# A change to a kernel

A Trainium2 kernel in raw Bass. Each change is traced through the code before it is run; then its result is given, and at the end why.

## The inputs

From the reference program:

~~~python
D_MODEL = 1024
BATCH = 1
SEQ = 1024
DEPTH = 2
CTX_LEN = 256
GRID_W = 64
HEAD_DIM = 64
GROUP_W = D_MODEL // 4
N_FOURIER_HEADS = GROUP_W // HEAD_DIM
N_Q_HEADS = GROUP_W // HEAD_DIM
N_KV_HEADS = 2
Q_PER_KV = N_Q_HEADS // N_KV_HEADS
KV_W = N_KV_HEADS * HEAD_DIM
WINDOW = 128
ATTN_BLOCK = 128
POOL_WINDOWS = (2, 4, 8, 16)
POOL_CH = GROUP_W // len(POOL_WINDOWS)
N_SGU_HEADS = 4
SGU_HEAD = GROUP_W // N_SGU_HEADS
SGU_CHUNK = 128
N_EXPERT_GROUPS = 4
EXPERTS_PER_GROUP = 8
N_EXPERTS = N_EXPERT_GROUPS * EXPERTS_PER_GROUP
TOP_K_FINE = 2
D_EXPERT = D_MODEL // 2
MOE_BLOCK = 128
ROPE_BASE = 10000.0
LN_EPS = 1e-6
NEG_INF = -1e30
RES_ALPHA = (2 * DEPTH) ** 0.25
INIT_BETA = (8 * DEPTH) ** -0.25
COL_FOURIER = 0
COL_Q = COL_FOURIER + GROUP_W
COL_K = COL_Q + N_Q_HEADS * HEAD_DIM
COL_V = COL_K + KV_W
COL_POOL = COL_V + KV_W
COL_U = COL_POOL + GROUP_W
COL_G = COL_U + GROUP_W
D_IN = COL_G + GROUP_W
kernel_name = 'hybrid_parallel_heads_flow_backbone'
def setup_inputs(seed: int = 0) -> dict:
    key = jax.random.key(seed)
    ks = jax.random.split(key, 24)
    f32 = jnp.float32
    L, D = DEPTH, D_MODEL
    def nrm(k, shape, fan_in, gain=1.0):
        return jax.random.normal(k, shape, f32) * (gain * fan_in ** -0.5)
    def std(k, shape, s=1.0):
        return jax.random.normal(k, shape, f32) * s
    return {
        'x': std(ks[0], (BATCH, SEQ, D)),
        'c': std(ks[1], (BATCH, D)),
        'ctx': std(ks[2], (BATCH, CTX_LEN, D)),
        'c_ctx': std(ks[3], (D,)),
        'w_ada': nrm(ks[4], (L, D, 6 * D), D, 0.5),
        'b_ada': std(ks[5], (L, 6 * D), 0.02),
        'w_in': nrm(ks[6], (L, D, D_IN), D),
        'w_fourier': nrm(ks[7], (L, GROUP_W, GROUP_W), GROUP_W),
        'attn_sink': std(ks[8], (L, N_Q_HEADS)),
        'w_pool': nrm(ks[9], (L, len(POOL_WINDOWS), POOL_CH, POOL_CH), POOL_CH),
        'pool_scale': 1.0 + std(ks[10], (L, GROUP_W), 0.1),
        'w_sgu': nrm(ks[11], (L, N_SGU_HEADS, SGU_CHUNK, SGU_CHUNK), SGU_CHUNK),
        'b_sgu': 1.0 + std(ks[12], (L, N_SGU_HEADS, SGU_CHUNK), 0.1),
        'w_out': nrm(ks[13], (L, D, D), D, INIT_BETA),
        'ln1_g': 1.0 + std(ks[14], (L, D), 0.1),
        'ln1_b': std(ks[15], (L, D), 0.02),
        'w_router_group': nrm(ks[16], (L, D, N_EXPERT_GROUPS), D),
        'w_router_expert': nrm(ks[17], (L, D, N_EXPERT_GROUPS, EXPERTS_PER_GROUP), D),
        'w_exp_gate': nrm(ks[18], (L, N_EXPERTS, D, D_EXPERT), D),
        'w_exp_up': nrm(ks[19], (L, N_EXPERTS, D, D_EXPERT), D),
        'w_exp_down': nrm(ks[20], (L, N_EXPERTS, D_EXPERT, D), D_EXPERT, INIT_BETA),
        'ln2_g': 1.0 + std(ks[21], (L, D), 0.1),
        'ln2_b': std(ks[22], (L, D), 0.02),
    }
def setup_inputs(seed=0):
    import zlib
    import numpy as np
    out = dict(_drawn_inputs(seed))
    spreads = {}
    factors = {'ctx': 8.0,
     'c_ctx': 4.513,
     'b_ada': 5.105,
     'attn_sink': 52.038,
     'pool_scale': 7.255,
     'b_sgu': 8.0}
    for name, (base, spread) in spreads.items():
        noise = np.random.default_rng([zlib.crc32(name.encode()), seed]).standard_normal(out[name].shape)
        drawn = base * np.exp(spread * noise) if base else spread * noise
        out[name] = jnp.asarray(drawn.astype(out[name].dtype))
    for name, factor in factors.items():
        out[name] = (out[name] * factor).astype(out[name].dtype)
    return out
~~~

## The kernel

This version passes the check below. Parts that the changes do not touch are left out, as marked.

~~~python
from contextlib import ExitStack
import numpy as np
import concourse.bass as bass
from concourse import mybir
F32 = mybir.dt.float32
I32 = mybir.dt.int32
ALU = mybir.AluOpType
ACT = mybir.ActivationFunctionType
AX = mybir.AxisListType.X
P = 128
D = 1024
KT = D // P
DEPTH = 2
SEQ, CTX = 1024, 256
LT, CT = SEQ // P, CTX // P
NT = LT + CT
HD = 64
NH, NKV = 4, 2
GW = D // 4
# ... lines 20 to 22 left out
JT = DE // P
# ... lines 24 to 29 left out
SCALE = float(HD) ** -0.5
# ... lines 31 to 36 left out
K_ID, K_TRI, K_ONE, K_ROT, K_CD, K_SD = (i * P for i in range(6))
# ... lines 38 to 45 left out
K_NEG = K_EPS + 1
K_KV = K_NEG + 1
K_N = K_KV + NKV
def constant_tables():
# ... lines 50 to 65 left out
    before = np.where(r[None, :] >= r[:, None], 0, NEG)
    after = np.where(r[None, :] <= r[:, None], 0, NEG)
# ... lines 68 to 88 left out
    def dft(n):
        R = n // P
# ... lines 91 to 100 left out
class Steps:
    def __init__(self, sem):
        self.sem, self.n, self.base = sem, 0, 0
# ... lines 104 to 106 left out
    def at(self):
        return self.base + self.n
    def enter(self, i, per):
        self.base, self.start, self.per = i * per, self.n, per
    def leave(self, times):
        assert self.n - self.start == self.per, (self.n - self.start, self.per)
        self.base, self.n = 0, self.start + times * self.per
def loop(nc, eng, start, end):
    return nc.Fori(start, end, 1, engines=bass.OrderedEngineSet([eng.engine]), hint_back_edge=True)
# ... lines 116 to 121 left out
def at_tile(t, width=P, base=0):
    return bass.ds(t * width + base, width) if not isinstance(t, int) else slice(base + t * width, base + (t + 1) * width)
# ... lines 124 to 129 left out
    def sem(name):
        taken.append(nc.alloc_semaphore(name + suffix))
        return taken[-1]
# ... lines 133 to 156 left out
def modulation(nc, g):
    a = g.a
    NC = 6 * D // 512
    with ExitStack() as ctx:
        sb = lambda n, s, dt=F32: ctx.enter_context(nc.sbuf_tensor(n, s, dt))
        sem = semaphores(nc, ctx, "")
# ... lines 163 to 166 left out
        row = sb("ada_row", [2, DEPTH, 6 * D])
        ps = [ctx.enter_context(nc.psum_tensor(f"ada_ps{i}", [P, 512], F32)) for i in range(NW)]
# ... lines 169 to 173 left out
        with nc.Block() as block:
# ... lines 175 to 203 left out
            def _(pe):
                pe.nop().then_inc(w_used, NW)
                pe.wait_ge(silu_done, 1)
                with loop(nc, pe, 0, CHUNKS // NW) as i:
                    for c in range(NW):
                        pe.wait_ge(w_in[c], i * 16 + 16)
                        pe.wait_ge(ps_free, i * NW + c + 1)
                        for k in range(KT):
                            for j in range(4):
                                mm = nc.tensor.matmul(ps[c][32 * j:32 * j + 2, 0:P], act_c[:, k, :],
# ... lines 214 to 248 left out
def gather_experts(nc, pool, g, t, q, idx, ya, yb, landed, copied, waited):
# ... lines 250 to 253 left out
    pool.indirect_dma_start(yb[q][:, :], None, g.y[:, :], bass.IndirectOffsetOnAxis(ap=idx[q][:, 1:2], axis=0)).then_inc(landed[q], 16)
def project(nc, g, m, l):
    a = g.a
    with ExitStack() as ctx:
        sb = lambda n, s, dt=F32: ctx.enter_context(nc.sbuf_tensor(f"{n}_{l}", s, dt))
        sem = semaphores(nc, ctx, f"_proj{l}")
        psum = lambda n, s: ctx.enter_context(nc.psum_tensor(f"{n}_{l}", s, F32))
# ... lines 261 to 282 left out
        if l:
            landed = [sem(f"y_landed{i}") for i in range(2)]
            copied, used = sem("idx_copied"), sem("y_used")
# ... lines 286 to 288 left out
        def tiles(eng, body, steps=None, per=0):
# ... lines 290 to 298 left out
        with nc.Block() as block:
            @block.sync
            def _(sp):
# ... lines 302 to 304 left out
                if l:
                    g2_of = lambda s: g.mods[l - 1, s:s + 1, 5 * D:6 * D].to_broadcast([P, D])
                    sp.dma_start(g2[:, 0, :], g2_of(0)).then_inc(vec_ld, 16)
                    for j, n in enumerate(("ln2_g", "ln2_b")):
                        sp.dma_start(ln2[:, j, :], a[n][l - 1:l, :].to_broadcast([P, D])).then_inc(vec_ld, 16)
# ... lines 310 to 315 left out
                else:
                    sp.dma_start(g.x[:, 2:LT, :], a["x"][0, 2 * P:, :].rearrange("(t p) d -> p t d", p=P)).then_inc(x_ld, 16)
                    sp.dma_start(g.x[:, LT:NT, :], a["ctx"][0].rearrange("(t p) d -> p t d", p=P)).then_inc(x_ld, 16)
# ... lines 319 to 324 left out
            def _(pool):
# ... lines 326 to 333 left out
                for lo in (0, P + SEQ):
                    nc.gpsimd.memset(m.kT[:, lo:lo + P], 0.0).then_inc(zero, 1)
# ... lines 336 to 354 left out
            def _(v):
                s = Steps(v_step)
                def normalise(t, q):
                    if not l and not (isinstance(t, int) and t < 2):
                        v.wait_ge(x_ld, 32)
                    if l:
# ... lines 361 to 367 left out
                        v.wait_ge(s.sem, s.at())
# ... lines 369 to 376 left out
                def step(t, q):
# ... lines 378 to 385 left out
                    if kv_only(t):
                        nc.vector.tensor_copy(m.kcT[:, at_tile(t, P, -LT * P)], C[:, 2, :]).then_inc(c_free, 1)
                    else:
                        nc.vector.tensor_copy(m.qT[:, :, at_tile(t)], C[:, 0:2, :])
                        nc.vector.tensor_copy(kdst[0][:, at_tile(t, P, kdst[1])], C[:, 2, :])
                        nc.vector.tensor_copy(m.pT[:, 0, at_tile(t, P, pdst)], C[:, 3, :]).then_inc(c_free, 1)
                        v.wait_ge(d_done, t + 1)
                        nc.vector.tensor_copy(m.pT[:, 1, at_tile(t, P, pdst)], Dk[:, :]).then_inc(d_free, 1)
# ... lines 394 to 403 left out
            def _(act):
                def modulate(t, q):
                    act.wait_ge(turned, t + 1)
                    for k in range(4):
                        i = nc.scalar.activation(hT[q][:, k, :], T[:, k, :], ACT.Identity,
                                                 bias=g.cols[:, l, stream(t), 0, k:k + 1], scale=g.cols[:, l, stream(t), 1, k:k + 1])
                    i.then_inc(mod_a, 1)
                def step(t, q):
# ... lines 412 to 420 left out
                    nc.scalar.activation(m.v[:, bass.ds(t + vb, 1), :].rearrange("p a c -> p (a c)"), B[:, GW:GW + P], ACT.Copy).then_inc(b_free, 1)
# ... lines 422 to 466 left out
def transform(nc, g, m, l):
    a = g.a
    ctx_out = l < DEPTH - 1
    R, RC = SEQ // P, CTX // P
    with ExitStack() as ctx:
        sb = lambda n, s, dt=F32: ctx.enter_context(nc.sbuf_tensor(f"{n}_{l}", s, dt))
        sem = semaphores(nc, ctx, f"_trans{l}")
        psum = lambda n, s: ctx.enter_context(nc.psum_tensor(f"{n}_{l}", s, F32))
# ... lines 475 to 483 left out
        X = sb("spectrumT", [P, 2, 2, NT * P])
# ... lines 485 to 487 left out
        M = [psum(f"mix_ps{i}", [P, 512]) for i in range(4)]
# ... lines 489 to 503 left out
        with nc.Block() as block:
            @block.sync
            def _(sp):
# ... lines 507 to 512 left out
                for w in range(4):
                    o = w % 2 * HD
                    sp.dma_start(wp[o:o + HD, w // 2, o:o + HD], a["w_pool"][l, w]).then_inc(pool_in, 16)
# ... lines 516 to 523 left out
            def _(v):
# ... lines 525 to 535 left out
                v.wait_ge(s.sem, s.at())
# ... lines 537 to 542 left out
                v.wait_ge(s.sem, s.at())
# ... lines 544 to 548 left out
                v.wait_ge(s.sem, s.at())
                if ctx_out:
                    nc.vector.tensor_tensor(zc[:, 1, :], m.a[:, LT, :], m.a[:, LT + 1, :], ALU.subtract).then_inc(z_done, 1)
                    nc.vector.tensor_tensor(zc[:, 0, :], m.a[:, LT, :], m.a[:, LT + 1, :], ALU.add).then_inc(z_done, 1)
# ... lines 553 to 567 left out
                v.wait_ge(s.sem, s.at())
                halves(B, A, 6, 6, (1, 1), upper, 0)
                halves(B, A, 6, 6, (1, 1), every, 1)
                v.wait_ge(s.sem, s.at())
                halves(A, B, 4, 4, (2, 2), every, 1)
                v.wait_ge(s.sem, s.at())
                halves(B, A, 0, 0, (4, 4), upper, 1)
                v.wait_ge(s.sem, s.at())
# ... lines 576 to 584 left out
                v.wait_ge(s.sem, s.at())
# ... lines 586 to 590 left out
                v.wait_ge(s.sem, s.at())
# ... lines 592 to 595 left out
                for i, (t, n) in enumerate(RUNS):
                    v.wait_ge(rot_mm, i + 1)
                    if i:
                        v.wait_ge(s.sem, s.at())
# ... lines 600 to 605 left out
            @block.scalar
            def _(act):
                for i, (st, k1, h) in enumerate(jobs):
                    act.wait_ge(dft_mm, i + 1)
                    dst = X[:, h, :, k1:SEQ:R] if st == 0 else X[:, h, :, SEQ + k1:SEQ + CTX:RC]
                    nc.scalar.activation(dst, Dp[i % 4][:, 0:2 * P].rearrange("p (c n) -> p c n", c=2), ACT.Copy).then_inc(dft_out, 1)
                act.wait_ge(pool_in, 80)
                for i, (t, (c0, n)) in enumerate([(t, sp_) for t in range(2) for sp_ in spans]):
                    act.wait_ge(pl_mm, i + 1)
                    o = c0 + (PAD if c0 < SEQ else 3 * PAD)
                    nc.scalar.activation(m.pT[:, t, o:o + n], Dp[i % 4][:, 0:n], ACT.Copy, scale=psc[:, t:t + 1]).then_inc(pl_out, 1)
# ... lines 617 to 619 left out
            @block.tensor
            def _(pe):
                pe.wait_ge(wf_in, 16)
                for h in range(2):
                    for c in range(2):
                        mm = nc.tensor.matmul(M[h][:, c * GW:(c + 1) * GW], g.k[:, (K_CD, K_SD)[c]:(K_CD, K_SD)[c] + P], wf[:, h, :],
                                              start=True, stop=True)
                mm.then_inc(wc_mm, 1)
# ... lines 628 to 636 left out
                for i, (st, k1, h) in enumerate(jobs):
# ... lines 638 to 640 left out
                    if st:
                        mm = nc.tensor.matmul(o, zc[:, k1, h * P:(h + 1) * P], dftc[:, k1, :], start=True, stop=True)
                    else:
                        parts = PARTS[k1]
                        for j, zi in enumerate(parts):
                            mm = nc.tensor.matmul(o, z[:, zi, h * P:(h + 1) * P], dft[:, k1, 2 * P * j:2 * P * (j + 1)],
                                                  start=j == 0, stop=j == len(parts) - 1)
                    mm.then_inc(dft_mm, 1)
# ... lines 649 to 659 left out
                for i, (h, (c0, n)) in enumerate([(h, sp_) for h in range(2) for sp_ in spans]):
                    if i >= 2:
                        pe.wait_ge(four_out, i - 1)
                    for j in range(4):
# ... lines 664 to 670 stand in the diff
    BW = 3 * P
    KW = BW + CTX
    with ExitStack() as ctx:
        sb = lambda n, s, dt=F32: ctx.enter_context(nc.sbuf_tensor(f"{n}_{l}", s, dt))
        sem = semaphores(nc, ctx, f"_att{l}")
        psum = lambda n, s: ctx.enter_context(nc.psum_tensor(f"{n}_{l}", s, F32))
        wo = sb("w_out", [P, KT, D])
        wr = sb("w_router", [P, KT, NR])
        ws = sb("w_sguT", [P, NH, P])
# ... lines 680 to 686 stand in the diff
        mx, mx2, den = sb("max_local", [P, 2]), sb("max_ctx", [P, 2]), sb("denominator", [P, NH])
        os = sb("heads_tok", [P, 2, GW])
        ys = [sb(f"mixT{i}", [P, KT, P]) for i in range(2)]
# ... lines 690 to 696 stand in the diff
        R = O[:, 0, 0:NR]
        n1, n2 = Norm(sb, sem, "norm1", D), Norm(sb, sem, "norm2", D)
        e = Core()
# ... lines 700 to 731 stand in the diff
            @block.sync
            def _(sp):
                def vectors(s, which):
                    for j in which:
                        sp.dma_start(vec[:, j, :], g.mods[l, s:s + 1, (j + 2) * D:(j + 3) * D].to_broadcast([P, D])).then_inc(
                            e.g1_in if j == 0 else e.vec_in, 16)
                sp.dma_start(sink[:, :], a["attn_sink"][l:l + 1, :].to_broadcast([P, NH])).then_inc(e.sink_in, 16)
# ... lines 739 to 744 left out
                for j, n in enumerate(("ln1_g", "ln1_b")):
                    sp.dma_start(ln1[:, j, :], a[n][l:l + 1, :].to_broadcast([P, D])).then_inc(e.ln1_in, 16)
                def step(t, q):
                    if isinstance(t, int) and t == LT + 1 and N > LT:
                        sp.wait_ge(e.y_used, LT)
                        vectors(1, (0,))
                        sp.wait_ge(e.vec_free, 1)
                        vectors(1, (1, 2))
# ... lines 753 to 759 stand in the diff
            def _(pool):
                def add_one(s):
                    pool.wait_ge(e.vec_in, 32 if s == 0 else 64)
                    nc.gpsimd.tensor_scalar(vec[:, 2, :], vec[:, 2, :], 1.0, None, ALU.add).then_inc(e.one_added, 1)
                    pool.wait_ge(e.one_added, s + 1)
                def step(t, q):
# ... lines 766 to 771 left out
                    if prj(t):
                        if not known(t, 2):
# ... lines 774 to 777 left out
                def gain_part(t):
                    x = g.x[:, bass.ds(t - 1, 1), :].rearrange("p a d -> p (a d)")
                    pool.wait_ge(e.norm1_done, t)
                    take_wait(pool, e.waited)
                    nc.gpsimd.tensor_tensor(x, x, ln1[:, 0, :], ALU.mult).then_inc(e.gained, 1)
                    pool.wait_ge(e.gained, t)
                    take_wait(pool, e.waited)
# ... lines 785 to 796 stand in the diff
                    nc.gpsimd.tensor_copy(ys[q][:, 6:8, :], m.pT[:, :, at_tile(t, P, o)]).then_inc(e.fp_ready, 1)
                def modulate_part(t, q):
                    if isinstance(t, int) and t == LT + 1:
                        add_one(1)
# ... lines 801 to 803 left out
                    pool.wait_ge(e.scaled2, t)
                    nc.gpsimd.tensor_tensor(h[:, :], h[:, :], vec[:, 1, :], ALU.add).then_inc(e.h2_ready, 1)
                    if isinstance(t, int) and t == LT:
                        pool.wait_ge(e.h2_ready, LT)
# ... lines 808 to 836 stand in the diff
                    nc.vector.tensor_tensor(sd[:, h], sink[:, h], mx2[:, :], ALU.subtract).then_inc(e.maxed, 1)
                def heads(t, q):
                    if known(t, 1):
                        v.wait_ge(e.o_turned, t)
# ... lines 841 to 849 stand in the diff
                    if not known(t, 1):
                        v.wait_ge(e.small_in, 64)
                    b = over(bs[:, :], HD)
                    r4 = lambda x: x.rearrange("p (h c) -> p h c", h=NH)
                    small(nc.vector.tensor_tensor(r4(os[:, 1, :]), r4(O[:, 1, :]), b, ALU.add))
                    v.wait_ge(s.sem, s.at())
                    small(nc.vector.tensor_tensor(os[:, 1, :], os[:, 1, :], m.u[:, bass.ds(t, 1), :].rearrange("p a c -> p (a c)"), ALU.mult))
                    nc.vector.tensor_tensor(r4(os[:, 0, :]), r4(O[:, 0, :]), over(den[:, :], HD), ALU.mult).then_inc(e.o_ready, 1)
                def step(t, q):
                    if att(t):
                        maxima(t, 0)
                    if rtr(t):
                        x = g.x[:, bass.ds(t - 2, 1), :].rearrange("p a d -> p (a d)")
# ... lines 863 to 872 left out
                    if rtr(t):
                        v.wait_ge(e.h2a_full, t - 1)
                        if known(t, 3):
# ... lines 876 to 879 left out
                    if prj(t):
                        u, h = t - 1, hb[1 - q]
                        x = g.x[:, bass.ds(t - 1, 1), :].rearrange("p a d -> p (a d)")
                        if isinstance(t, int) and t in (1, LT + 1):
                            v.wait_ge(e.g1_in, 16 if t == 1 else 32)
                        if known(t, 3):
                            v.wait_ge(stored[1 - q], (t - 1 - (1 - q)) * 8)
                            v.wait_ge(e.h2b_full, t - 2)
                        v.wait_ge(e.y1_full, t)
                        nc.vector.tensor_tensor(h[:, :], Y[:, :, :].rearrange("p a n -> p (a n)"), vec[:, 0, :], ALU.mult).then_inc(e.y_used, 1)
                        v.wait_ge(e.y_used, t)
                        small(nc.vector.scalar_tensor_tensor(x, x, ALPHA, h[:, :], ALU.mult, ALU.add))
                        v.wait_ge(s.sem, s.at())
                        rows_norm(nc, v, s, x, x, n1, u).then_inc(e.norm1_done, 1)
                        if last(t - 1):
                            v.wait_ge(e.norm1_done, N)
                            nc.vector.tensor_tensor(x, x, ln1[:, 0, :], ALU.mult).then_inc(e.gained, 1)
                            v.wait_ge(e.gained, N)
                            nc.vector.tensor_tensor(x, x, ln1[:, 1, :], ALU.add).then_inc(e.x_ready, 1)
# ... lines 899 to 905 stand in the diff
                    act.wait_ge(e.maxed, t * 4 + pair * 2 + 2)
                    if known(t, 1):
                        act.wait_ge(e.pt_full, t * 6 + 3 * pair - 3)
# ... lines 909 to 921 stand in the diff
                        act.wait_ge(e.pv_done, t * 2 + pair)
                    if is_ctx(t):
                        act.wait_ge(e.pt_full, t * 6 + pair * 3 + 3)
                        nc.scalar.activation(pT[:, :, 3:5, :], T[1 - pair][:, :, :].rearrange("p (a j) n -> p a j n", a=2),
                                             ACT.Copy).then_inc(e.pt_free, 3)
                        return
                    for j in range(3):
                        lo, hi = 4 * j, min(4 * j + 4, 10)
                        act.wait_ge(e.pt_full, t * 6 + pair * 3 + j + 1)
                        nc.scalar.activation(flat[:, lo:hi, :], T[(1 + pair + j) % 2][:, 0:hi - lo, :], ACT.Copy).then_inc(e.pt_free, 1)
                def step(t, q):
                    if prj(t):
                        act.wait_ge(e.o_turned, t)
                        if known(t, 3):
                            act.wait_ge(e.y1_full, t - 2)
                        nc.scalar.activation(ys[1 - q][:, 0:4, :], T[0][:, :, :], ACT.Copy).then_inc(e.o_free, 1)
                    if att(t):
                        exps(t, 0)
                        copy_turned(t, 0)
                        exps(t, 1)
                    if rtr(t):
                        act.wait_ge(e.r_full, t - 1)
# ... lines 944 to 963 stand in the diff
                    blocks = [[0, 1, 2, 3], [4, 5, 6, 7], [8, 9]] if not is_ctx(t) else [[3, 4, 8, 9]]
                    for j, group in enumerate(blocks):
                        if pair == 0 and j == 0:
                            if known(t, 1):
                                pe.wait_ge(e.pt_free, t * 6)
                        elif pair == 0 and j == 1:
                            if known(t, 1):
                                pe.wait_ge(e.o_free, t)
                        elif pair == 1 and j < 2 and rtr(t):
                            pe.wait_ge(e.h2T_ready, t * 2 - 3 + j)
                        else:
                            pe.wait_ge(e.pt_free, t * 6 + 3 * pair + j - 1)
                        for n, b in enumerate(group):
                            tr = nc.tensor.transpose(T[(1 + pair + j) % 2][:, n, :], flat[:, b * P:(b + 1) * P], ident)
                        tr.then_inc(e.pt_full, 3 if is_ctx(t) else 1)
                def values(t, pair):
                    pe.wait_ge(e.pt_free, t * 6 + 3 * pair + 3)
                    if pair == 0 and known(t, 1):
                        pe.wait_ge(e.o_ready, t)
                    if pair == 0 and rtr(t):
                        pe.wait_ge(e.r_used, t - 1)
                    for i in range(2):
# ... lines 986 to 993 stand in the diff
                    sg = m.sg[:, bass.ds(t, 1), :].rearrange("p a c -> p (a c)")
                    for h in range(NH):
                        nc.tensor.matmul(O[:, 1, h * HD:(h + 1) * HD], ws[:, h, :], sg[:, h * HD:(h + 1) * HD], start=True, stop=True)
                def project_half(t, q, half):
                    if half == 0:
                        pe.wait_ge(e.o_free, t)
                        pe.wait_ge(e.fp_ready, t)
                        if known(t, 2):
                            pe.wait_ge(e.y_used, t - 1)
                    for j, k in enumerate((2, 3, 6, 7, 0, 1, 4, 5)):
                        mm = nc.tensor.matmul(Y[:, half, :], ys[1 - q][:, j, :], wo[:, k, half * 512:(half + 1) * 512], start=j == 0, stop=j == KT - 1)
# ... lines 1005 to 1011 stand in the diff
                        pe.wait_ge(e.pt_free, t * 6)
                        for j in range(4):
                            tr = nc.tensor.transpose(T[0][:, j, :], os[:, j // 2, j % 2 * P:(j % 2 + 1) * P], ident)
                        tr.then_inc(e.o_turned, 1)
                    if prj(t):
                        if not known(t, 2):
# ... lines 1018 to 1022 left out
                    if rtr(t):
# ... lines 1024 to 1026 left out
                        elif prj(t):
                            pe.wait_ge(e.o_free, t)
# ... lines 1029 to 1036 left out
                    if rtr(t):
                        pe.wait_ge(e.h2T_ready, t * 2 - 2)
                        pe.wait_ge(e.o_ready, t if att(t) else N)
                        if known(t, 3):
                            pe.wait_ge(e.r_used, t - 2)
                        for k in range(KT):
                            mm = nc.tensor.matmul(R, hT[:, k, :], wr[:, k, :], start=k == 0, stop=k == KT - 1)
                        mm.then_inc(e.r_full, 1)
                    if att(t):
                        if not known(t, 1):
                            pe.wait_ge(e.small_in, 64)
                        values(t, 0)
# ... lines 1049 to 1055 stand in the diff
    NB_MAX = N * P * 2 // P + NE
    NB_MIN = N * P * 2 // P
    CB = N * P // P
    with ExitStack() as ctx:
        sb = lambda n, s, dt=F32: ctx.enter_context(nc.sbuf_tensor(f"{n}_{l}", s, dt))
        sem = semaphores(nc, ctx, f"_moe{l}")
        psum = lambda n, s: ctx.enter_context(nc.psum_tensor(f"{n}_{l}", s, F32))
# ... lines 1063 to 1070 left out
        both = sb("expert_both", [P, N, NE])
# ... lines 1072 to 1080 left out
        place = [sb(f"slot_{n}", [P, N, 2], I32) for n in ("block", "row")]
        place_f = [sb(f"slot_{n}_f", [P, N, 2]) for n in ("block", "row")]
# ... lines 1083 to 1092 left out
        T = psum("rows_turned", [P, KT, P])
        H = [psum(f"gate_up{i}", [P, 4, P]) for i in range(2)]
        Y = psum("down", [P, 2, 512])
        tok_ps, tab_ps = H[0][:, 0, 0:NBT], H[1][0:1, 0, 0:NBT]
        before, total = psum("tokens_before", [P, N * NE]), psum("tile_total", [P, N * NE])
# ... lines 1098 to 1106 left out
        def blocks(eng, body):
            eng.wait_ge(table_ready, 1)
            full = eng.value_load(tab[0:1, NBT:NBT + 1], min_val=NB_MIN // 2, max_val=NB_MAX // 2)
            begun = eng.value_load(tab[0:1, NBT + 1:NBT + 2], min_val=NB_MIN // 2, max_val=(NB_MAX + 1) // 2)
            with loop(nc, eng, 0, full) as i:
                for q in range(2):
                    body(i, q)
            with eng.If_lt(eng.to_reg(full), eng.to_reg(begun)):
                body(full, 0)
            return full, begun
        with nc.Block() as block:
            @block.sync
            def _(sp):
                def weights(i, q):
                    b = i * 2 + q
                    e = sp.value_load(tab[0:1, bass.ds(b, 1)], min_val=0, max_val=NE - 1)
                    sp.wait_ge(h_full, b * 4 + 4)
                    for w, n, s in ((wg, "w_exp_gate", g_in), (wu, "w_exp_up", u_in)):
                        src = a[n][l][bass.ds(e, 1)].rearrange("a (p k) n -> p (a k) n", k=KT)
# ... lines 1126 to 1133 left out
            def _(pool):
                pool.wait_ge(slots_ready, 1)
                def fetch(b, i, q):
                    nc.gpsimd.tensor_copy(idx[q][:, :], tok[:, bass.ds(b, 1)]).then_inc(copied, 1)
                    pool.wait_ge(copied, b + 1)
                    take_wait(pool, waited)
                    pool.indirect_dma_start(xg[q][:, :], None, g.h2[:, :],
                                            bass.IndirectOffsetOnAxis(ap=idx[q][:, 0:1], axis=0)).then_inc(rows_in[q], 16)
# ... lines 1142 to 1152 left out
            def _(v):
                s = Steps(v_step)
                step = lambda i: i.then_inc(s.sem, s.up())
                done = lambda: v.wait_ge(s.sem, s.at())
# ... lines 1157 to 1222 left out
                tt(cmp_e[:, :], end_col[:, 0:1].to_broadcast([NE, NBT]), g.k[0:NE, K_IOTA:K_IOTA + NBT], ALU.is_le).then_inc(cmp_ready, 1)
# ... lines 1224 to 1283 left out
            def _(act):
                act.wait_ge(exp_in, 1)
                nc.scalar.activation(gexp[:, :, :], gdiff[:, :, :], ACT.Exp).then_inc(exp_out, 1)
                act.wait_ge(exp_in, 2)
                nc.scalar.activation(eexp[:, :], ediff[:, :], ACT.Exp).then_inc(exp_out, 1)
                for q in range(2):
                    act.nop().then_inc(stored[q], 16)
                def outputs(i, q):
# ... lines 1292 to 1300 left out
                    act.dma_start(g.y[at_tile(b), :], yo[q][:, :]).then_inc(stored[q], 16)
                blocks(act, outputs)
            @block.tensor
            def _(pe):
# ... lines 1305 to 1314 left out
                for i in range(2 * N):
                    mm = nc.tensor.matmul(tok_ps, row_hot[:, i // 2, i % 2, :], blk_hot[:, i // 2, i % 2, :], start=i == 0, stop=i == 2 * N - 1)
                mm.then_inc(slots_summed, 1)
# ... lines 1318 to 1323 left out
                def expert(i, q):
# ... lines 1325 to 1327 left out
                    for j in range(JT):
                        pe.wait_ge(hid_done, b * 4 + j + 1)
                        for w, o in ((wg, 0), (wu, 1)):
                            if j == 0 and o == 1:
                                pe.wait_ge(u_in[q], i * 16 + 16)
                            for k in range(KT):
                                mm = nc.tensor.matmul(H[j % 2][:, o, :], w[q][:, k, j * P:(j + 1) * P], xT[:, k, :], start=k == 0, stop=k == KT - 1)
                        mm.then_inc(h_full, 1)
# ... lines 1336 to 1338 left out
                    for h in range(2):
                        pe.wait_ge(y_done, b * 2 + h + 1)
                        for j in range(JT):
                            mm = nc.tensor.matmul(Y[:, h, :], hid[:, j, :], wd[q][:, j, h * 512:(h + 1) * 512], start=j == 0, stop=j == JT - 1)
                        mm.then_inc(y_full, 1)
                turn(0, 0, 0)
                blocks(pe, expert)
def finish(nc, g):
    l, BUF = DEPTH - 1, 4
    with ExitStack() as ctx:
        sb = lambda n, s, dt=F32: ctx.enter_context(nc.sbuf_tensor(f"{n}_end", s, dt))
        sem = semaphores(nc, ctx, "_end")
# ... lines 1351 to 1357 left out
        first, both, scaled, summed = sem("first_gated"), sem("both_gated"), sem("g2_applied"), sem("x_added")
        p_step, ready, normed, gained, x_ready = sem("p_step"), sem("factors_ready"), sem("normalised"), sem("gained"), sem("x_ready")
        landed, stored = [sem(f"y_landed{i}") for i in range(BUF)], sem("x_stored")
        with nc.Block() as block:
            @block.sync
            def _(sp):
                sp.dma_start(g2[:, :], g.mods[l, 0:1, 5 * D:6 * D].to_broadcast([P, D])).then_inc(vec_ld, 16)
                for j, n in enumerate(("ln2_g", "ln2_b")):
                    sp.dma_start(ln2[:, j, :], g.a[n][l:l + 1, :].to_broadcast([P, D])).then_inc(vec_ld, 16)
# ... lines 1367 to 1369 left out
                sp.wait_ge(stored, 16 * LT)
            @block.gpsimd
            def _(pool):
# ... lines 1373 to 1376 left out
                for t in range(LT + 1):
                    if t < LT:
# ... lines 1379 to 1384 left out
                        pool.wait_ge(s.sem, s.at())
                        nc.gpsimd.tensor_tensor(r, r, k(K_NH), ALU.pow).then_inc(s.sem, s.up())
                        pool.wait_ge(s.sem, s.at())
# ... lines 1388 to 1396 left out
            def _(act):
                for t in range(LT + 1):
                    if t < LT:
                        y = ya[t % BUF][:, :]
                        act.wait_ge(landed[t % BUF], (t // BUF) * 32 + 32)
                        nc.scalar.activation(y, y, ACT.Copy, scale=g.gate[:, t, 0:1]).then_inc(first, 1)
                    if t:
                        y = ya[(t - 1) % BUF][:, :]
                        act.wait_ge(ready, t)
                        nc.scalar.activation(y, y, ACT.Identity, bias=mean[(t - 1) % 2][:, :], scale=rstd[(t - 1) % 2][:, :]).then_inc(normed, 1)
            @block.vector
            def _(v):
                s = Steps(v_step)
                for t in range(LT + 1):
                    if t < LT:
                        y, x = ya[t % BUF][:, :], g.x[:, t, :]
                        v.wait_ge(first, t + 1)
# ... lines 1414 to 1428 left out
def build(nc, a, out):
    g = Core()
    with ExitStack() as ctx:
        def sb(name, shape, dt=F32):
            return ctx.enter_context(nc.sbuf_tensor(name, shape, dt))
# ... lines 1434 to 1445 left out
        for l in range(DEPTH):
            with ExitStack() as mix:
                def ms(name, shape, dt=F32):
                    return mix.enter_context(nc.sbuf_tensor(f"{name}{l}", shape, dt))
# ... lines 1450 to 1489 left out
~~~

## The check

Each version is built for the chip and then run in the instruction-level simulator with its race detector on. The run must end, and the outputs must be finite and agree with the reference within bounds. A version can fail by a data race, a semaphore race, a deadlock, NaN or inf, wrong values, a read of memory that it has not written, or a refusal by the build. The simulator fills memory that was never written with NaN and refuses most reads of bytes that still belong to an earlier tile. The race detector takes semaphore waits and drains, with what follows from them, as order. Queue order serves between TensorE's matmuls and transposes, except in the row-tile case below; on another engine it does not order a compute instruction's write after an earlier compute instruction's read, whatever the distance. It also counts as data races, when nothing orders them, two engines on one PSUM bank and 32-partition quadrant, reads included; two matmuls from different row tiles of one tiling mode into one bank and quadrant; and two Pool instructions in which different Q7 cores both read or both write the same 16 partitions, the cores being counted from each operand's start partition. A wait on an engine's compute instruction covers its earlier compute instructions. Most reads of SBUF or PSUM bytes last written under another tensor's name are refused, padding included.

## Change 1, to the kernel above

~~~diff
--- before.py
+++ after.py
@@ -664,7 +664,6 @@
                         mm = nc.tensor.matmul(M[i % 2][:, 0:n], wc[:, j // 2, j % 2, h * P:(h + 1) * P], X[:, j // 2, j % 2, c0:c0 + n],
                                               start=j == 0, stop=j == 3)
                     mm.then_inc(four_mm, 1)
-PER_B = 44
 def attend(nc, g, m, l):
     a = g.a
     N = NT if l < DEPTH - 1 else LT
@@ -680,7 +679,6 @@
         bs, sink = sb("b_sgu", [P, NH]), sb("sink", [P, NH])
         vec = sb("mod2", [P, 3, D])
         ln1 = sb("ln1", [P, 2, D])
-        qs = [sb(f"q_head{i}", [P, NH, P]) for i in range(2)]
         pr = [sb(f"probs{i}", [P, 2, KW]) for i in range(2)]
         pT = sb("probsT", [P, 2, KW // P, P])
         nm, sums, sd, se = sb("neg_max", [P, NH]), sb("sums", [P, 2, NH]), sb("sink_diff", [P, NH]), sb("sink_exp", [P, NH])
@@ -690,7 +688,7 @@
         hb = [sb(f"h2_{i}", [P, D]) for i in range(2)]
         hT = sb("h2T", [P, KT, P])
         S = psum("scores", [P, 2, 512])
-        SC = psum("scores_ctx", [P, 2, CTX])
+        SC = psum("scores_far", [P, 4, P])[:, 0:2, :]
         T = [psum(f"turn{i}", [P, 4, P]) for i in range(2)]
         O = psum("head_out", [P, 2, GW])
         Y = psum("proj", [P, 2, 512])
@@ -700,32 +698,24 @@
         e.norm1_done, e.gained, e.x_ready, e.waited, e.sink_in = (
             sem(n) for n in ("norm1_done", "gained", "x_ready", "waited", "sink_in"))
         e.g1_in, e.ln1_in = sem("g1_in"), sem("ln1_in")
+        e.far_scored = sem("far_scored")
         e.scored, e.maxed, e.expd, e.pt_full, e.pt_free, e.pv_done, e.o_ready = (
             sem(n) for n in ("scored", "maxed", "expd", "pt_full", "pt_free", "pv_done", "o_ready"))
-        e.o_turned, e.o_free, e.fp_ready, e.q_ready, e.y0_full, e.y1_full, e.y_used = (
-            sem(n) for n in ("o_turned", "o_free", "fp_ready", "q_ready", "y0_full", "y1_full", "y_used"))
+        e.o_turned, e.o_free, e.fp_ready, e.y0_full, e.y1_full, e.y_used = (
+            sem(n) for n in ("o_turned", "o_free", "fp_ready", "y0_full", "y1_full", "y_used"))
         e.norm2_done, e.scaled2, e.h2_ready, e.h2a_full, e.h2b_full, e.h2T_ready, e.r_full = (
             sem(n) for n in ("norm2_done", "scaled2", "h2_ready", "h2a_full", "h2b_full", "h2T_ready", "r_full"))
         e.r_used, e.v_step, e.w_in, e.vec_in, e.small_in, e.vec_free, e.one_added = (
             sem(n) for n in ("r_used", "v_step", "w_in", "vec_in", "small_in", "vec_free", "one_added"))
         stored = [sem(f"h2_stored{i}") for i in range(2)]
         is_ctx = lambda t: isinstance(t, int) and t >= LT
-        FIRST, PAIRS = 3, 2
-        def iterations(eng, body, steps=None, per=0):
-            for t in range(FIRST):
-                body(t, t % 2)
-            with loop(nc, eng, 0, PAIRS) as i:
-                if steps:
-                    steps.enter(i, per)
-                for j in range(2):
-                    body(i * 2 + (FIRST + j), (FIRST + j) % 2)
-            if steps:
-                steps.leave(PAIRS)
-            for t in range(FIRST + 2 * PAIRS, N + 2):
+        def iterations(body):
+            for t in range(N + 2):
                 body(t, t % 2)
         att = lambda t: not isinstance(t, int) or t < N
         prj = lambda t: not isinstance(t, int) or 1 <= t <= N
         rtr = lambda t: not isinstance(t, int) or t >= 2
+        first = lambda t: BW if is_ctx(t) else 0
         last = lambda t: isinstance(t, int) and t == N - 1
         known = lambda t, lo: not isinstance(t, int) or t >= lo
         with nc.Block() as block:
@@ -753,7 +743,7 @@
                     if rtr(t):
                         sp.wait_ge(e.h2_ready, t - 1)
                         sp.dma_start(g.h2[at_tile(t - 2), :], hb[q][:, :]).then_inc(stored[q], 16)
-                iterations(sp, step)
+                iterations(step)
                 for i in range(2):
                     sp.wait_ge(stored[i], 16 * N // 2)
             @block.gpsimd
@@ -785,12 +775,6 @@
                     nc.gpsimd.tensor_tensor(x, x, ln1[:, 1, :], ALU.add).then_inc(e.x_ready, 1)
                 def attention_part(t, q):
                     if known(t, 2):
-                        pool.wait_ge(e.scored, t * 2 - 2)
-                    for kv in range(NKV):
-                        own_rows = g.k[:, K_KV + kv:K_KV + kv + 1].unsqueeze(2).to_broadcast([P, 2, P])
-                        i = nc.gpsimd.tensor_tensor(qs[q][:, 2 * kv:2 * kv + 2, :], m.qT[:, :, at_tile(t)], own_rows, ALU.mult)
-                    i.then_inc(e.q_ready, 1)
-                    if known(t, 2):
                         pool.wait_ge(e.y1_full, t - 1)
                     nc.gpsimd.tensor_copy(ys[q][:, 4:6, :], m.four[:, :, at_tile(t)])
                     o = PAD if not is_ctx(t) else 3 * PAD
@@ -808,29 +792,28 @@
                         nc.gpsimd.engine_nop().then_inc(e.vec_free, 1)
                 attention_part(0, 0)
                 add_one(0)
-                iterations(pool, step)
+                iterations(step)
             @block.vector
             def _(v):
                 s = Steps(e.v_step)
                 small = lambda i: i.then_inc(s.sem, s.up())
                 def maxima(t, pair):
                     v.wait_ge(e.scored, t * 2 + pair + 1)
-                    h = slice(2 * pair, 2 * pair + 2)
+                    h = slice(pair, NH, 2)
                     if not is_ctx(t):
-                        kind = 1 if not isinstance(t, int) else 0 if t == 0 else 2 if t == LT - 1 else 1
+                        kind = 0 if t == 0 else 2 if t == LT - 1 else 1
                         mask = g.k[:, K_MASK + kind * 2 * P:K_MASK + (kind + 1) * 2 * P].rearrange("p (s j) -> p s j", s=2)
                         for i in range(2):
                             own = S[:, i, 0:4 * P].rearrange("p (s w j) -> p s w j", s=2, w=2)[:, :, 0, :]
                             small(nc.vector.tensor_tensor(own, own, mask, ALU.add))
                         v.wait_ge(s.sem, s.at())
-                        small(nc.vector.tensor_reduce(mx[:, :], S[:, :, 0:BW], AX, ALU.max))
+                    small(nc.vector.tensor_reduce(mx[:, :], S[:, :, first(t):BW + P], AX, ALU.max))
                     if pair or known(t, 1):
                         v.wait_ge(e.maxed, t * 4 + pair * 2)
                     small(nc.vector.tensor_reduce(mx2[:, :], SC[:, :, :], AX, ALU.max))
                     v.wait_ge(s.sem, s.at())
-                    if not is_ctx(t):
-                        small(nc.vector.tensor_tensor(mx2[:, :], mx[:, :], mx2[:, :], ALU.max))
-                        v.wait_ge(s.sem, s.at())
+                    small(nc.vector.tensor_tensor(mx2[:, :], mx[:, :], mx2[:, :], ALU.max))
+                    v.wait_ge(s.sem, s.at())
                     small(nc.vector.scalar_tensor_tensor(mx2[:, :], mx2[:, :], SCALE, sink[:, h], ALU.mult, ALU.max))
                     v.wait_ge(s.sem, s.at())
                     nc.vector.tensor_scalar(nm[:, h], mx2[:, :], -1.0, None, ALU.mult).then_inc(e.maxed, 1)
@@ -841,9 +824,8 @@
                     v.wait_ge(e.expd, t * 2 + 2)
                     small(nc.vector.tensor_tensor(den[:, :], sums[:, 1, :], se[:, :], ALU.add))
                     v.wait_ge(s.sem, s.at())
-                    if not is_ctx(t):
-                        small(nc.vector.tensor_tensor(den[:, :], den[:, :], sums[:, 0, :], ALU.add))
-                        v.wait_ge(s.sem, s.at())
+                    small(nc.vector.tensor_tensor(den[:, :], den[:, :], sums[:, 0, :], ALU.add))
+                    v.wait_ge(s.sem, s.at())
                     small(nc.vector.reciprocal(den[:, :], den[:, :]))
                     v.wait_ge(s.sem, s.at())
                     v.wait_ge(e.pv_done, t * 2 + 2)
@@ -899,7 +881,7 @@
                     if att(t):
                         heads(t, q)
                 v.wait_ge(e.sink_in, 16)
-                iterations(v, step, s, PER_B)
+                iterations(step)
             @block.scalar
             def _(act):
                 def exps(t, pair):
@@ -909,13 +891,12 @@
                         if pair == 0:
                             act.wait_ge(e.o_ready, t)
                     for i in range(2):
-                        h = 2 * pair + i
-                        if not is_ctx(t):
-                            nc.scalar.activation(pr[pair][:, i, 0:BW], S[:, i, 0:BW], ACT.Exp, bias=nm[:, h:h + 1], scale=SCALE,
-                                                 accum_out=sums[:, 0, h:h + 1])
-                        nc.scalar.activation(pr[pair][:, i, BW:KW], SC[:, i, :], ACT.Exp, bias=nm[:, h:h + 1], scale=SCALE,
+                        h = 2 * i + pair
+                        nc.scalar.activation(pr[pair][:, i, first(t):BW + P], S[:, i, first(t):BW + P], ACT.Exp, bias=nm[:, h:h + 1], scale=SCALE,
+                                             accum_out=sums[:, 0, h:h + 1])
+                        nc.scalar.activation(pr[pair][:, i, BW + P:KW], SC[:, i, :], ACT.Exp, bias=nm[:, h:h + 1], scale=SCALE,
                                              accum_out=sums[:, 1, h:h + 1])
-                    nc.scalar.activation(se[:, 2 * pair:2 * pair + 2], sd[:, 2 * pair:2 * pair + 2], ACT.Exp).then_inc(e.expd, 1)
+                    nc.scalar.activation(se[:, pair:NH:2], sd[:, pair:NH:2], ACT.Exp).then_inc(e.expd, 1)
                 def copy_turned(t, pair):
                     flat = pT[:, :, :, :].rearrange("p a j n -> p (a j) n")
                     if pair or known(t, 1):
@@ -944,20 +925,26 @@
                         nc.scalar.activation(g.logits[:, bass.ds(t - 2, 1), :].rearrange("p a n -> p (a n)"), R, ACT.Copy).then_inc(e.r_used, 1)
                     if att(t):
                         copy_turned(t, 1)
-                iterations(act, step)
+                iterations(step)
             @block.tensor
             def _(pe):
                 ident = g.k[:, K_ID:K_ID + P]
                 def scores(t, q, pair):
                     if pair or known(t, 1):
                         pe.wait_ge(e.expd, t * 2 + pair)
-                    for i in range(2):
-                        qh = qs[q][:, 2 * pair + i, :]
+                    own = [slice(i * HD, (i + 1) * HD) for i in range(2)]
+                    qh = [m.qT[o, pair, at_tile(t)] for o in own]
+                    def near(i):
                         if not is_ctx(t):
-                            keys = m.kT[:, bass.ds(t * P, BW)] if not isinstance(t, int) else m.kT[:, t * P:t * P + BW]
-                            nc.tensor.matmul(S[:, i, 0:BW], qh, keys, start=True, stop=True)
-                        mm = nc.tensor.matmul(SC[:, i, :], qh, m.kcT[:, :], start=True, stop=True)
-                    mm.then_inc(e.scored, 1)
+                            nc.tensor.matmul(S[:, i, 0:BW], qh[i], m.kT[own[i], t * P:t * P + BW], start=True, stop=True)
+                        nc.tensor.matmul(S[:, i, BW:BW + P], qh[i], m.kcT[own[i], 0:P], start=True, stop=True)
+                    def far(i):
+                        return nc.tensor.matmul(SC[:, i, :], qh[i], m.kcT[own[i], P:2 * P], start=True, stop=True)
+                    near(0)
+                    far(1).then_inc(e.far_scored, 1)
+                    near(1)
+                    pe.wait_ge(e.far_scored, t * 2 + pair + 1)
+                    far(0).then_inc(e.scored, 1)
                 def turn_probs(t, pair):
                     pe.wait_ge(e.expd, t * 2 + pair + 1)
                     flat = pr[pair][:, :, :].rearrange("p a n -> p (a n)")
@@ -986,8 +973,8 @@
                         js = range(5) if not is_ctx(t) else (3, 4)
                         for j in js:
                             block = t + j if j < 3 else LT + 2 + j - 3
-                            v = m.v[:, bass.ds(block, 1), :].rearrange("p a c -> p (a c)")[:, pair * HD:(pair + 1) * HD]
-                            h = 2 * pair + i
+                            v = m.v[:, bass.ds(block, 1), :].rearrange("p a c -> p (a c)")[:, i * HD:(i + 1) * HD]
+                            h = 2 * i + pair
                             mm = nc.tensor.matmul(O[:, 0, h * HD:(h + 1) * HD], pT[:, i, j, :], v, start=j == js[0], stop=j == 4)
                     mm.then_inc(e.pv_done, 1)
                 def gate(t):
@@ -1005,7 +992,6 @@
                     mm.then_inc((e.y0_full, e.y1_full)[half], 1)
                 def step(t, q):
                     if att(t):
-                        pe.wait_ge(e.q_ready, t + 1)
                         scores(t, q, 0)
                     if prj(t):
                         pe.wait_ge(e.o_ready, t)
@@ -1049,7 +1035,7 @@
                         turn_probs(t, 1)
                         gate(t)
                         values(t, 1)
-                iterations(pe, step)
+                iterations(step)
 def route_and_experts(nc, g, l):
     a = g.a
     N = NT if l < DEPTH - 1 else LT
~~~

### Trace

1. The hunks, in order.
 - `PER_B` goes.
 - The `qs` buffers (2 × 4 × 128 × 4 = 4096 bytes per partition) go.
 - `SC` becomes a `[P, 2, P]` view of a new `[P, 4, P]` PSUM tensor.
 - `q_ready` goes and `far_scored` comes. `iterations` is a plain unrolled `for t in range(N + 2)`, and `first(t)` is added.
 - Pool loses its `scored` wait and the two masked q products.
 - `maxima` now uses strided head columns, and context tiles also go through `mx` and, in `heads`, `sums[:, 0]`.
 - `exps` reads 512 columns from `S` and 128 from `SC`.
 - `scores` uses 64-row operands in four groups, with a wait inside.
 - `values` swaps the roles of `pair` and `i`.
 - PE no longer waits on `q_ready`.

2. PSUM space. `S` is 2 × 512 fp32, two banks; `[P, 4, P]` is 512 fp32, one bank; `T` takes two, `O` one (2 × 256), `Y` two. The sum is 8 banks, as before. `SC[:, i, :]` is 128 fp32 wide and both halves share one bank. Slicing an AP again is already done by `own = S[...].rearrange(...)[:, :, 0, :]`. SBUF shrinks.

3. Do the heads still line up? The old Pool code wrote `qs[q][:, 2 * kv:2 * kv + 2, :]` from `m.qT[:, :, tile]` masked by `own_rows` of kv, so head 2·kv + slot is slot `slot` of `qT` on kv's rows. The table behind `K_KV` is left out; rows 64·kv onward is the reading that agrees with the two-kv layout of 128 key rows. The new `qh[i] = m.qT[o, pair, ...]` has kv = i, slot = pair, so head 2i + pair. `h = 2 * i + pair` in `exps` and `values`, `slice(pair, NH, 2)` in `maxima`, and `se[:, pair:NH:2]` all name it: pair 0 gives heads 0, 2; pair 1 gives 1, 3. Values: the old column block was `pair * HD` with pair = kv; now it is `i * HD` with i = kv. `O[:, 0, h*HD...]` keeps the old output position, so `wo`'s order stands. `sink[:, h]` with h a step-2 slice is `[P, 2]`, matching `mx2`.

4. Key columns. `near` writes `S[:, i, 0:384]` from `kT` and `384:512` from `kcT[0:128]`; `far` writes 128 columns from `kcT[128:256]`. `pr` gets `0:512` and `512:640`, the same order as before (block 3 context low, block 4 context high). `turn_probs` for context uses blocks 3, 4, 8, 9, all written when `first(t)` = 384. Two matmuls with `start=True` share the `S` bank: the second clears bits, not data, and neither group accumulates further, so the first result survives, as the Trainium skill's PSUM page has it.

5. Operand legality. `lhsT` and `rhs` both start at partition 64·i with 64 rows, and the output has 128 partitions from 0. The row tile follows the SBUF start, 0 or 64, both allowed starts. Output lengths 384 and 128 stay in one bank.

6. Row tiles in one bank: is there a conflict? Bank `S0` is written only by `near(0)` from row tile 0, and bank `S1` only by `near(1)` from row tile 64. The `SC` bank is written by `far(1)` (rows 64) and then `far(0)` (rows 0). Between them stands `pe.wait_ge(e.far_scored, t * 2 + pair + 1)`. Values: t=0 pair 0 waits 1, pair 1 waits 2; t=5 pair 0 waits 11; t=9 pair 1 waits 20. One increment is issued per call, so each count is exact and reachable, and the wait follows its own `far(1)`. The next pair's `far(1)` against the earlier `far(0)`: `pe.wait_ge(e.expd, t * 2 + pair)` leads through ACT's wait on `maxed` and Vector's on `scored`, which sits on `far(0)`. That closes every call after the first.

7. Does `scored` on `far(0)` cover `near(1)`, on the other row tile? The TensorE page states that matmuls end in program order, making an increment on the last tile's matmul sound, and the check counts a wait on an engine's compute instruction as covering its earlier compute instructions. So Vector's read of `S[:, 1]` is ordered.

8. Reuse of `S` and `SC` by PE. ACT's final instruction of `exps` carries `expd`, so its reads of both are covered. Vector's reads end before `maxed`: the reductions are followed by `v.wait_ge(s.sem, s.at())` before the combine. A PSUM collision between ACT and Vector on `S` needs both in the same pair; ACT waits for `maxed` at t·4 + pair·2 + 2, and the next Vector read waits on a `scored` that follows `expd`. Ordered both ways.

9. `mx` on context tiles. The reduce now has no step wait in front when `is_ctx(t)`. Is the previous reader of `mx` finished? That reader, `tensor_tensor(mx2, mx, mx2)`, is followed at once by a step wait, so yes. For ordinary tiles the mask adds are waited before the reduce. At t=8, `S[:, :, 384:512]` is fully written by `near`, so nothing stale enters. `mx2` keeps its `maxed` wait.

10. `sums[:, 0]` on context tiles is now written by `exps` for all four heads (h = 0, 2, then 1, 3) before `expd` reaches 2t + 2, and `den` adds it after that wait. The write over last tile's sums follows `act.wait_ge(e.o_ready, t)`, and `o_ready` comes after `den` was read. Its denominators are complete: 128 + 128 context keys plus sink.

11. Unrolling. Formerly t = 0, 1, 2, then 3 to 6 in the loop, then 7 to N+1; now 0 to N+1 as integers. Tests such as `known(t, 3)` are true for 3 to 6, `t == LT` and `last(t)` are false there (t=7 with N=8 was already unrolled), and `kind` is 1 there. Step counts grow through `s.up()` with base 0, so `at()` is right without `PER_B`. The `stored` wait at t=4, q=0: (4−1−1)·8 = 16, one store of tile 1, correct.

12. What did `q_ready` and Pool's `scored` wait also hold? `scores` reads only `qT`, `kT`, `kcT`, all made before the `attend` block. Pool's `ys` writes keep `y1_full, t - 1`, and PE's read keeps `fp_ready, t`. Vector's scratch `hb` keeps `stored` and `h2b_full`. ACT's `ys` write keeps `y1_full, t - 2`. Can Vector's own `gained` increment at t=N precede Pool's (N−1)th? Vector handles `g.x` tile N−2 earlier in that step, which needs Pool's `x_ready` N−1; the wait line is left out. Norm scratch reuse likewise lies partly in omitted lines, a residual doubt.

13. Deadlock: one self-satisfied wait is added and two cross-engine waits are removed, so no cycle is formed.

14. Weighing: no printed line yields a fault. The riskiest new access is `far(0)` into the `SC` bank just written from the other row tile by `far(1)`; the `far_scored` wait closes it. The remaining risk is an ordering that used to pass through `q_ready` inside omitted lines. The forecast is that the version passes.

Verdict before the run: it passes the check (chance of passing: 85 in 100).

### Result

The version passed the check. It also gave the right result on a Trainium2 chip.

## Why change 1 passed

A near version failed with a data race:

~~~text
PsumBankConflict: PSUM bank conflict (core 0): PE WRITE(scores_ctx_0) and the earlier PE WRITE(scores_ctx_0) both use PSUM bank 2, partitions 0-31, and nothing orders them: the earlier instruction is PE instruction #1563 and engine PE is only synchronized with PE instructions through #1560. PSUM collision: two Tensor Engine matmuls from different row tiles (stationary operands at SBUF partitions 0 and 64, tiling mode 64x128) write the same PSUM bank quadrant (partitions 0-127 and 0-127) without ordering. The PE array runs different row tiles of one tiling mode concurrently; on trn2 this is NRT error 1004 (PSUM_COLLISION) at 4 or more fp32 columns per matmul and silently wrong sums at 1-2 col [cut]
~~~

From that version to this one (the hunks that bear on the fault; one other is left out):

~~~diff
--- before.py
+++ after.py
@@ -689,5 +689,5 @@
         hT = sb("h2T", [P, KT, P])
         S = psum("scores", [P, 2, 512])
-        SC = psum("scores_ctx", [P, 2, CTX])
+        SC = psum("scores_far", [P, 4, P])[:, 0:2, :]
         T = [psum(f"turn{i}", [P, 4, P]) for i in range(2)]
         O = psum("head_out", [P, 2, GW])
@@ -699,4 +699,5 @@
             sem(n) for n in ("norm1_done", "gained", "x_ready", "waited", "sink_in"))
         e.g1_in, e.ln1_in = sem("g1_in"), sem("ln1_in")
+        e.far_scored = sem("far_scored")
         e.scored, e.maxed, e.expd, e.pt_full, e.pt_free, e.pv_done, e.o_ready = (
             sem(n) for n in ("scored", "maxed", "expd", "pt_full", "pt_free", "pv_done", "o_ready"))
@@ -715,4 +716,5 @@
         prj = lambda t: not isinstance(t, int) or 1 <= t <= N
         rtr = lambda t: not isinstance(t, int) or t >= 2
+        first = lambda t: BW if is_ctx(t) else 0
         last = lambda t: isinstance(t, int) and t == N - 1
         known = lambda t, lo: not isinstance(t, int) or t >= lo
@@ -806,12 +808,11 @@
                             small(nc.vector.tensor_tensor(own, own, mask, ALU.add))
                         v.wait_ge(s.sem, s.at())
-                        small(nc.vector.tensor_reduce(mx[:, :], S[:, :, 0:BW], AX, ALU.max))
+                    small(nc.vector.tensor_reduce(mx[:, :], S[:, :, first(t):BW + P], AX, ALU.max))
                     if pair or known(t, 1):
                         v.wait_ge(e.maxed, t * 4 + pair * 2)
                     small(nc.vector.tensor_reduce(mx2[:, :], SC[:, :, :], AX, ALU.max))
                     v.wait_ge(s.sem, s.at())
-                    if not is_ctx(t):
-                        small(nc.vector.tensor_tensor(mx2[:, :], mx[:, :], mx2[:, :], ALU.max))
-                        v.wait_ge(s.sem, s.at())
+                    small(nc.vector.tensor_tensor(mx2[:, :], mx[:, :], mx2[:, :], ALU.max))
+                    v.wait_ge(s.sem, s.at())
                     small(nc.vector.scalar_tensor_tensor(mx2[:, :], mx2[:, :], SCALE, sink[:, h], ALU.mult, ALU.max))
                     v.wait_ge(s.sem, s.at())
@@ -893,8 +893,7 @@
                     for i in range(2):
                         h = 2 * i + pair
-                        if not is_ctx(t):
-                            nc.scalar.activation(pr[pair][:, i, 0:BW], S[:, i, 0:BW], ACT.Exp, bias=nm[:, h:h + 1], scale=SCALE,
-                                                 accum_out=sums[:, 0, h:h + 1])
-                        nc.scalar.activation(pr[pair][:, i, BW:KW], SC[:, i, :], ACT.Exp, bias=nm[:, h:h + 1], scale=SCALE,
+                        nc.scalar.activation(pr[pair][:, i, first(t):BW + P], S[:, i, first(t):BW + P], ACT.Exp, bias=nm[:, h:h + 1], scale=SCALE,
+                                             accum_out=sums[:, 0, h:h + 1])
+                        nc.scalar.activation(pr[pair][:, i, BW + P:KW], SC[:, i, :], ACT.Exp, bias=nm[:, h:h + 1], scale=SCALE,
                                              accum_out=sums[:, 1, h:h + 1])
                     nc.scalar.activation(se[:, pair:NH:2], sd[:, pair:NH:2], ACT.Exp).then_inc(e.expd, 1)
@@ -934,12 +933,17 @@
                     if pair or known(t, 1):
                         pe.wait_ge(e.expd, t * 2 + pair)
-                    for i in range(2):
-                        own = slice(i * HD, (i + 1) * HD)
+                    own = [slice(i * HD, (i + 1) * HD) for i in range(2)]
+                    qh = [m.qT[o, pair, at_tile(t)] for o in own]
+                    def near(i):
                         if not is_ctx(t):
-                            nc.tensor.matmul(S[:, i, 0:BW], m.qT[own, pair, at_tile(t)], m.kT[own, bass.ds(t * P, BW)], start=True, stop=True)
-                    for i in range(2):
-                        own = slice(i * HD, (i + 1) * HD)
-                        mm = nc.tensor.matmul(SC[:, i, :], m.qT[own, pair, at_tile(t)], m.kcT[own, :], start=True, stop=True)
-                    mm.then_inc(e.scored, 1)
+                            nc.tensor.matmul(S[:, i, 0:BW], qh[i], m.kT[own[i], t * P:t * P + BW], start=True, stop=True)
+                        nc.tensor.matmul(S[:, i, BW:BW + P], qh[i], m.kcT[own[i], 0:P], start=True, stop=True)
+                    def far(i):
+                        return nc.tensor.matmul(SC[:, i, :], qh[i], m.kcT[own[i], P:2 * P], start=True, stop=True)
+                    near(0)
+                    far(1).then_inc(e.far_scored, 1)
+                    near(1)
+                    pe.wait_ge(e.far_scored, t * 2 + pair + 1)
+                    far(0).then_inc(e.scored, 1)
                 def turn_probs(t, pair):
                     pe.wait_ge(e.expd, t * 2 + pair + 1)
~~~

The riskiest point is the PSUM bank behind `SC`, which both key/value row groups write. `qh[0]` and `m.kcT[own[0], ...]` start at SBUF partition 0, while `qh[1]` starts at 64, so `far(1)` and `far(0)` are matmuls from different row tiles into one bank and all its quadrants.

The near version ran both `SC[:, i, :]` matmuls back to back in `for i in range(2)`. The message names that pair: stationary operands at 0 and 64, tiling mode 64x128, both writing `scores_ctx_0` in bank 2, with PE synchronized only through #1560 while the earlier write is #1563. Queue order does not serve across row tiles of one tiling mode that write one bank and quadrant. That rule is stated by the check, the message and the Trainium skill's PSUM page alike.

Here `far(1).then_inc(e.far_scored, 1)` puts the increment on the matmul itself, and `pe.wait_ge(e.far_scored, t * 2 + pair + 1)` stands before `far(0)`. One increment per call makes the count exact. The following call's `far(1)` is ordered behind `far(0)` through `scored`, `maxed` and `expd`.

The other score matmuls need no such wait. `near(0)` writes only `S[:, 0]` and `near(1)` only `S[:, 1]`. Each is 512 fp32, a whole bank, written from a single row tile.

The first 128 context keys moved into `S`. `first(t)` keeps context tiles from reading the first 384 columns, which `near` does not write for them and which still hold an earlier tile's scores.

The trace in hindsight. Step 6 decided it: it split the banks by row tile, found `SC` the only shared one, and closed it with the `far_scored` wait. Its counts recompute: 11 at t=5 pair 0 and 20 at t=9 pair 1. Eight banks, 4096 freed bytes and the stored count 16 also recompute. 

Step 3 rested on a guess about the left-out table behind `K_KV`; the right values on both simulator and chip support it. Step 12 left open the `gained` and Norm scratch ordering in left-out lines. The pass settles these for the race detector, and the chip run shows a correct result without proving the ordering.

To carry over. When masked full-height matmuls are replaced by matmuls on 64-row operands at partitions 0 and 64, list which row tile writes each PSUM bank. Where two of one tiling mode share a bank and quadrant, look for a wait that covers the first matmul, directly or through other engines, or an explicit drain, before the second.
